# A change to a kernel

A Trainium2 kernel in raw Bass. Each change is traced through the code before it is run; then its result is given, and at the end why.

## The inputs

From the reference program:

~~~python
D_MODEL = 1024
BATCH = 1
SEQ = 1024
DEPTH = 1
D_MIX = D_MODEL
D_REC = D_MIX // 2
N_REC_BLOCKS = 8
REC_BLOCK = D_REC // N_REC_BLOCKS
CONV_WIDTH = 4
RGLRU_C = 8.0
D_ATT = D_MIX - D_REC
HEAD_DIM = 64
N_HEADS = D_ATT // HEAD_DIM
Q_BLOCK = 128
D_IN_PROJ = 2 * D_REC + 3 * D_ATT + N_HEADS
N_EXPERTS = 32
TOP_K = 4
D_EXPERT = D_MODEL
SWIGLU_LIMIT = 7.0
SWIGLU_ALPHA = 1.702
EXPERT_BLOCK = 128
EPS = 1e-6
kernel_name = "hybrid_rglru_fox_moe_layer"
_drawn_inputs = setup_inputs
def setup_inputs(seed: int = 0) -> dict:
    key = jax.random.key(seed)
    ks = jax.random.split(key, 24)
    f32 = jnp.float32
    L = DEPTH
    def nrm(k, shape, scale):
        return jax.random.normal(k, shape, f32) * scale
    a0 = jax.random.uniform(ks[9], (L, D_REC), f32, 0.9, 0.999)
    sig = a0 ** (1.0 / RGLRU_C)
    rg_lambda = jnp.log(sig) - jnp.log1p(-sig)
    return {
        "x": nrm(ks[0], (BATCH, SEQ, D_MODEL), 1.0),
        "ln1_w": 1.0 + nrm(ks[1], (L, D_MODEL), 0.02),
        "w_in": nrm(ks[2], (L, D_MODEL, D_IN_PROJ), D_MODEL ** -0.5),
        "conv_w": nrm(ks[3], (L, CONV_WIDTH, D_REC), CONV_WIDTH ** -0.5),
        "conv_b": nrm(ks[4], (L, D_REC), 0.02),
        "w_rg_a": nrm(ks[5], (L, N_REC_BLOCKS, REC_BLOCK, REC_BLOCK), REC_BLOCK ** -0.5),
        "b_rg_a": nrm(ks[6], (L, D_REC), 0.02),
        "w_rg_i": nrm(ks[7], (L, N_REC_BLOCKS, REC_BLOCK, REC_BLOCK), REC_BLOCK ** -0.5),
        "b_rg_i": nrm(ks[8], (L, D_REC), 0.02),
        "rg_lambda": rg_lambda,
        "b_forget": jax.random.uniform(ks[10], (L, N_HEADS), f32, 1.0, 4.0),
        "q_norm_w": 1.0 + nrm(ks[11], (L, HEAD_DIM), 0.02),
        "k_norm_w": 1.0 + nrm(ks[12], (L, HEAD_DIM), 0.02),
        "rec_out_norm_w": 1.0 + nrm(ks[13], (L, D_REC), 0.02),
        "attn_out_norm_w": 1.0 + nrm(ks[14], (L, D_ATT), 0.02),
        "w_out": nrm(ks[15], (L, D_MIX, D_MODEL), D_MIX ** -0.5),
        "ln2_w": 1.0 + nrm(ks[16], (L, D_MODEL), 0.02),
        "w_router": nrm(ks[17], (L, D_MODEL, N_EXPERTS), D_MODEL ** -0.5),
        "b_router": nrm(ks[18], (L, N_EXPERTS), 0.01),
        "w_gate_up": nrm(ks[19], (L, N_EXPERTS, D_MODEL, 2 * D_EXPERT), D_MODEL ** -0.5),
        "b_gate_up": nrm(ks[20], (L, N_EXPERTS, 2 * D_EXPERT), 0.02),
        "w_down": nrm(ks[21], (L, N_EXPERTS, D_EXPERT, D_MODEL), D_EXPERT ** -0.5),
        "b_down": nrm(ks[22], (L, N_EXPERTS, D_MODEL), 0.02),
    }
def setup_inputs(seed=0):
    import zlib
    import numpy as np
    out = dict(_drawn_inputs(seed))
    spreads = {}
    factors = {'b_rg_a': 4.714,
     'b_rg_i': 4.983,
     'q_norm_w': 2.759,
     'k_norm_w': 2.759,
     'b_gate_up': 6.825,
     'b_down': 7.832}
    for name, (base, spread) in spreads.items():
        noise = np.random.default_rng([zlib.crc32(name.encode()), seed]).standard_normal(out[name].shape)
        drawn = base * np.exp(spread * noise) if base else spread * noise
        out[name] = __import__('jax').numpy.asarray(drawn.astype(out[name].dtype))
    for name, factor in factors.items():
        out[name] = (out[name] * factor).astype(out[name].dtype)
    return out
~~~

## The kernel

This version passes the check below. Parts that the changes do not touch are left out, as marked.

~~~python
from contextlib import ExitStack
import concourse.bass as bass
from concourse import mybir
P = 128
D = 1024
S = 1024
T = S // P
KT = D // P
DR = 512
CT = DR // P
H, HD = 8, 64
TAPS = 4
# ... lines 13 to 18 left out
EPS = 1e-6
# ... lines 20 to 25 left out
KIB = 1024
# ... lines 27 to 30 left out
        self.eng, self.sem, self.n = eng, sem, 0
# ... lines 32 to 35 left out
def stage_a(nc, m, a):
    with ExitStack() as ctx:
        def at(name, shape, dt, off):
            return nc.alloc_sbuf_tensor_at("A_" + name, shape, dt, offset=m.base + off)
        def sem(name):
            m.done_sems.append(nc.alloc_semaphore(name="A_" + name))
            return m.done_sems[-1]
        def psum(name, shape):
            return ctx.enter_context(nc.psum_tensor("A_" + name, shape, F32))
# ... lines 45 to 62 left out
        square = at("square", [P, S], F32, o)
# ... lines 64 to 110 left out
        qk_s, sq_s, ms_mm, ms_s, rs_s, qkn_s = (sem(n) for n in ("qk_s", "sq_s", "ms_mm", "ms_s", "rs_s", "qkn_s"))
        tables, hi_s, mid_s, rest_s, rs_mm = (sem(n) for n in ("tables", "hi_s", "mid_s", "rest_s", "rs_mm"))
# ... lines 113 to 142 left out
        def _(pool):
# ... lines 144 to 152 left out
            for row, src in ((40, a.q_norm_w), (41, a.k_norm_w)):
                for half in range(2):
                    pool.dma_start(prm_rows[row:row + 1, half * HD:(half + 1) * HD], src).then_inc(prm_in, 16)
            pool.dma_start(bf[:], a.b_forget[0:1, :].to_broadcast([P, H])).then_inc(wf_in, 16)
# ... lines 157 to 189 left out
        def _(act):
            step = Chain(act, act_step)
            def split_hi(n):
                act.wait_ge(w_in_s[n % 3], 16 * (n // 3 + 1))
                if n < 16:
                    if n >= 2:
                        act.wait_ge(proj_s, n - 1)
                    act.activation(w_hi[n % 2][:], w_st[n % 3][:], ACT.Copy).then_inc(whi_s, 1)
                else:
                    if n == 16:
                        act.wait_ge(rec_s, CT)
                    act.activation(v_hi[:, :, (n - 16) * P:(n - 15) * P], w_st[n % 3][:], ACT.Copy).then_inc(whi_s, 1)
# ... lines 202 to 206 left out
            def root(t):
                act.wait_ge(rstd_pre, t + 1)
                act.activation(rstd[:, t:t + 1], ss[:, t:t + 1], ACT.Sqrt).then_inc(rstd_ok, 1)
            def h_part(g):
                half, k = g // KT, g % KT
                act.wait_ge(turned, g + 1)
                act.activation(h_hi[:, k, half * 512:(half + 1) * 512], p_g[g % 2][:, g // 2 % 2, :], ACT.Copy,
                               scale=ln1[:, k:k + 1]).then_inc(h_hi_s, 1)
# ... lines 215 to 231 left out
            def recur(c):
# ... lines 233 to 245 left out
                act.activation(rgate[:], rgate[:], ACT.Tanh, scale=decay_pos[:, c:c + 1]).then_inc(tanh_s, 1)
                act.activation(denom[:], decay[:], ACT.Square).then_inc(tanh_s, 1)
                act.wait_ge(var_s, c + 1)
                act.activation(denom[:], denom[:], ACT.Sqrt).then_inc(sqrt_s, 1)
            for n in range(16):
# ... lines 251 to 254 left out
                if n < 8 and n % 2 == 0:
# ... lines 256 to 258 left out
                    act.activation(u_pad[:, TAPS - 1:TAPS - 1 + S], pin, ACT.Copy).then_inc(u_s, 1)
                    if n == 0:
# ... lines 261 to 265 left out
                        act.activation(zexp[:, 0:CT], zabs[:, 0:CT], ACT.Exp, scale=-1.0).then_inc(lam_exp, 1)
# ... lines 267 to 274 left out
                else:
# ... lines 276 to 278 left out
                    act.activation(m.qk[:, j, :], pin, ACT.Copy).then_inc(qk_s, 1)
                    act.wait_ge(qk_s, j + 1)
                    act.activation(square[:], m.qk[:, j, :], ACT.Square).then_inc(sq_s, 1)
# ... lines 282 to 290 left out
                    if j == 1:
                        act.wait_ge(lam_abs, 2)
                        act.activation(zexp, zabs, ACT.Exp, scale=-1.0).then_inc(lam_exp, 1)
# ... lines 294 to 296 left out
                    elif j == 6:
                        act.wait_ge(rec_ms, 1)
                        act.activation(rec_rs[:], rec_rs[:], ACT.Sqrt).then_inc(rec_root, 1)
# ... lines 300 to 304 left out
            act.wait_ge(ms_s, 1)
            act.activation(rs[:], rs[:], ACT.Sqrt).then_inc(rs_s, 1)
            act.wait_ge(rs_s, 1)
            act.activation(rs_b[0:NR, :], rs[:], ACT.Copy).then_inc(hi_s, 1)
            act.wait_ge(rest_s, 1)
            act.activation(rs_b[32:32 + NR, :], rs[:], ACT.Copy).then_inc(mid_s, 1)
            act.wait_ge(c_zero, 1)
            act.wait_ge(c_s, 1)
            act.activation(m.c_b[0:H, :], c_row[:], ACT.Copy).then_inc(c_hi_s, 1)
            for t in range(T):
                act.wait_ge(v_mm, t + 1)
                act.activation(m.v[:, t, :], p_in[(t // 2) % 2][:, t % 2, :], ACT.Copy).then_inc(v_act, 1)
                if t == 0:
                    act.wait_ge(c_rest, 1)
                    act.activation(m.c_b[32:32 + H, :], c_row[:], ACT.Copy).then_inc(c_mid_s, 1)
        @block.vector
        def _(dve):
# ... lines 322 to 327 left out
            def log1p_exp(w, turn):
                e, one, diff, mask, log = (q[:, 0:w] for q in (zexp, zone, zdiff, zmask, zlog))
                dve.wait_ge(lam_exp, turn)
                dve.tensor_scalar(one, e, 1.0, None, ALU.add).then_inc(lam_one, 1)
                dve.wait_ge(lam_one, turn)
# ... lines 333 to 338 left out
                dve.wait_ge(lam_log, turn)
                step(dve.tensor_tensor(log, log, diff, ALU.mult))
                step(dve.tensor_tensor(log, log, mask, ALU.add))
            def mean(t):
                dve.wait_ge(squared, t + 1)
                step(dve.tensor_scalar(ss[:, t:t + 1], ss[:, t:t + 1], 1.0 / D, EPS, ALU.mult, ALU.add))
                dve.reciprocal(ss[:, t:t + 1], ss[:, t:t + 1]).then_inc(rstd_pre, 1)
# ... lines 346 to 381 left out
            def norm_qk(j):
                dve.wait_ge(rs_mm, j + 1)
# ... lines 384 to 386 left out
            def forget():
                dve.wait_ge(f_turned, 1)
                zz = z.rearrange("p (t h) -> p t h", h=H)
                dve.tensor_tensor(zz, p_g[1][:, 1, 0:T * H].rearrange("p (t h) -> p t h", h=H),
                                  bf[:].unsqueeze(1).to_broadcast([P, T, H]), ALU.add).then_inc(z_s, 1)
# ... lines 392 to 405 left out
            for n in range(16):
# ... lines 407 to 442 left out
                elif n == 13:
                    dve.wait_ge(rec_mm, 1)
                    step(dve.tensor_scalar(rec_rs[:], p_g[1][:].rearrange("p a b -> p (a b)"), EPS, None, ALU.add))
                    dve.reciprocal(rec_rs[:], rec_rs[:]).then_inc(rec_ms, 1)
# ... lines 447 to 457 left out
            dve.reciprocal(rs[:], rs[:]).then_inc(ms_s, 1)
# ... lines 459 to 473 left out
        def _(pe):
# ... lines 475 to 480 left out
            pe.transpose(p_g[1][:, 1, 0:50], prm_rows[0:50, :], m.ident[0:50, 0:50]).then_inc(prm_mm, 1)
            def turn(g):
                half, k = g // KT, g % KT
                pe.wait_ge(normed, 4 * half + 4)
                if g == 3:
                    pe.wait_ge(prm_s, 1)
                if g >= 4:
                    pe.wait_ge(h_lo_s, g - 3)
                for t in range(4):
                    ins = pe.transpose(p_g[g % 2][:, g // 2 % 2, t * P:(t + 1) * P],
                                       x_rows[:, 4 * half + t, k * P:(k + 1) * P], m.ident[:])
                ins.then_inc(turned, 1)
# ... lines 493 to 508 left out
            def mean_squares(j):
# ... lines 510 to 512 left out
                for g in range(QG):
                    ins = pe.matmul(p_g[0][32 * g:32 * g + NR, 0, 0:QW], m.head_cols[:, NR - 2 - 2 * j:2 * NR - 2 - 2 * j],
                                    square[:, g * QW:(g + 1) * QW], start=j == 0, stop=j == 2 * CT - 1)
                ins.then_inc(ms_mm, 1)
            def rec_squares():
                pe.wait_ge(rec_add, CT - 1)
                for half in range(2):
                    ins = pe.matmul(p_g[1][:, half, :], m.rec_ones[:], rec_all[:, half * 512:(half + 1) * 512],
                                    start=True, stop=True)
                ins.then_inc(rec_mm, 1)
            def spread_root(j):
# ... lines 524 to 531 left out
                ins.then_inc(rs_mm, 1)
            def gates(c):
# ... lines 534 to 539 left out
                for half in range(2):
                    for g, w in enumerate((wa, wi)):
                        for b in range(2):
                            r, o_ = slice(b * HD, (b + 1) * HD), (b + g) % 2 * HD
                            ins = pe.matmul(p_g[g][o_:o_ + HD, half, :], w[r, c, :],
                                            conv[c % 2][r, half * 512:(half + 1) * 512], start=True, stop=True)
                ins.then_inc(rg_mm, 1)
            for g in range(KT):
                turn(g)
            for k in range(KT):
                turn(KT + k)
# ... lines 551 to 568 left out
            for t in range(T):
                ins = pe.transpose(p_g[1][:, 1, t * H:(t + 1) * H], f_t[:, t * P:(t + 1) * P], m.ident[0:H, 0:H])
# ... lines 571 to 581 left out
            for t in range(T):
                ins = pe.transpose(p_g[1][0:H, t // 4, (t % 4) * P:(t % 4 + 1) * P], m.logf[:, t * H:(t + 1) * H],
                                   m.ident[:])
# ... lines 585 to 601 left out
def stage_b(nc, m, a):
    with ExitStack() as ctx:
        def at(name, shape, dt, off):
            return nc.alloc_sbuf_tensor_at("B_" + name, shape, dt, offset=m.base + off)
        def sem(name):
            return ctx.enter_context(nc.semaphore("B_" + name))
# ... lines 608 to 614 left out
        row_inv = at("row_inv", [P, T * H], F32, 202 * KIB + 512)
        probs_s = [at(f"probs_s{i}", [P, S // 2], F32, (160 + 2 * i) * KIB) for i in range(2)]
        square = at("square", [P, CT, 2 * P], F32, 196 * KIB)
        p_s = [ctx.enter_context(nc.psum_tensor(f"B_p_s{i}", [P, S], F32)) for i in range(2)]
        p_t = ctx.enter_context(nc.psum_tensor("B_p_t", [P, S], F32))
        p_o = [ctx.enter_context(nc.psum_tensor(f"B_p_o{i}", [P, DR], F32)) for i in range(2)]
# ... lines 621 to 627 stand in the diff
        NS = 4 * NU
        blocks = [(T - 1 - q, q) for q in range(T // 2)]
        def where(n):
            u, e = n // 4, n % 4
            return blocks[u // 4][e // 2], 2 * (u % 4) + e % 2
        def tile_of(n):
            u, e = n // 4, n % 4
            return (slim if e >= 2 else wide)[(2 * u + e % 2) % 3]
        def last_use(n):
            e, q = n % 4, 2 * (n // 4) + n % 2 - 3
            return None if q < 0 else 4 * (q // 2) + q % 2 + (2 if e >= 2 else 0)
        def turned_of(n):
            return (probs_s if n % 4 >= 2 else probs_t)[n % 2]
# ... lines 641 to 646 stand in the diff
            if h < 2:
                return [p_s[h][:, 0:512], p_s[h][:, 512:S]]
            return [p_t[:, 0:512], p_t[:, 512:S]] if h % 2 == 0 else [p_o[0][:], p_o[1][:]]
        block = ctx.enter_context(nc.Block())
        @block.sync
        def _(sp):
            for k in range(KT - 2):
                if k:
                    sp.wait_ge(wo_in, 16 * k)
                if k == 5:
                    sp.wait_ge(cs_mm, H)
                sp.dma_start(wo_raw[:, k, :], a.w_out[0, k * P:(k + 1) * P, :]).then_inc(wo_in, 16)
        @block.tensor
        def _(pe):
            def spread(h):
                if h >= 4:
                    if h - 2 in BY_DVE:
                        pe.wait_ge(cs_dve, BY_DVE[h - 2])
                    else:
                        pe.wait_ge(cs_act, BY_ACT[h - 2])
                for half, out in enumerate(spread_home(h)):
                    ins = pe.matmul(out, m.sel[:, h:h + 1].to_broadcast([3 * 32, P]),
                                    m.c_b[:, half * 512:(half + 1) * 512], start=True, stop=True)
                ins.then_inc(cs_mm, 1)
            def score_pair(n):
                i, h = where(n)
# ... lines 673 to 678 stand in the diff
                        r = slice(e * HD, (e + 1) * HD)
                        pe.matmul(p_s[e][:, c0:c1], m.qk[r, h // 2, i * P:(i + 1) * P],
                                  m.qk[r, CT + h // 2, c0:c1], start=True, stop=True)
                for e in range(2):
                    pe.matmul(p_s[e][:, L - P:L], m.ident_b[:], m.mask_b[:], start=False, stop=True,
# ... lines 684 to 714 stand in the diff
                                        turned_of(n + e)[:, b * P:(b + 1) * P], start=b == 0, stop=b == i,
                                        skip_group_check=True)
                ins.then_inc(pv_mm, 1)
            def sums(q):
# ... lines 719 to 726 stand in the diff
            pe.wait_ge(cs_dve, BY_DVE[0])
            pe.wait_ge(cs_act, BY_ACT[1])
            score_pair(0)
# ... lines 730 to 734 left out
            for u in range(NU):
                n = 4 * u
                if u + 1 < NU:
                    score_pair(n + 4)
# ... lines 739 to 752 stand in the diff
        def _(act):
            def key_rows(h):
                act.wait_ge(cs_mm, h + 1)
                for half, src in enumerate(spread_home(h)):
                    ins = act.activation(c_key[:, h, half * 512:(half + 1) * 512], src, ACT.Copy)
                ins.then_inc(cs_act, 1)
            def exps(n):
                L = P * (where(n)[0] + 1)
# ... lines 761 to 772 stand in the diff
                    act.wait_ge(sum_mm, q)
                for side in range(2):
                    act.activation(square[:, :, side * P:(side + 1) * P], m.att[:, :, rows_of(q, side)],
# ... lines 776 to 778 left out
            exps(0)
            exps(1)
            key_rows(5)
# ... lines 782 to 797 stand in the diff
                    act.activation(m.wo_hi[:, k, :], wo_raw[:, k, :], ACT.Copy).then_inc(wo_hi_s, 1)
                if u % 4 == 0 and u:
                    squares(u // 4 - 1)
            squares(T // 2 - 1)
        @block.vector
        def _(dve):
# ... lines 804 to 809 left out
            def subtract(n):
                i, h = where(n)
                L = P * (i + 1)
                dve.wait_ge(score_mm, n + 1)
                if n < 16:
                    if h in BY_DVE:
                        dve.wait_ge(cs_dve, BY_DVE[h])
# ... lines 817 to 823 stand in the diff
                dve.wait_ge(score_s, n + 1)
# ... lines 825 to 853 stand in the diff
            key_rows(4)
# ... lines 855 to 863 stand in the diff
                if u:
                    out_rows(u - 1, 1)
                keep_turned(n + 1)
# ... lines 867 to 883 stand in the diff
            return nc.alloc_sbuf_tensor_at("C_" + name, shape, dt, offset=m.base + off)
        def sem(name):
            return ctx.enter_context(nc.semaphore("C_" + name))
# ... lines 887 to 891 left out
        br_row = at("br_row", [P, E_], F32, 61 * KIB)
        h2t = [at(f"h2t{i}", [P, KT, P], F32, (96 + 4 * i) * KIB) for i in range(2)]
        x2 = [at(f"x2{i}", [P, D], F32, (104 + 4 * i) * KIB) for i in range(2)]
# ... lines 895 to 908 stand in the diff
        h2_s, h2_mm, h2t_s, log_mm, log_s = (sem(n) for n in ("h2_s", "h2_mm", "h2t_s", "log_mm", "log_s"))
        sum_out = [sem(f"sum_out{i}") for i in range(2)]
        x2_out, h2_out = [sem(f"x2_out{i}") for i in range(2)], [sem(f"h2_out{i}") for i in range(2)]
# ... lines 912 to 914 left out
        def _(sp):
            for i in range(2):
                k = KT - 2 + i
                sp.dma_start(wo_raw[:, k, :], a.w_out[0, k * P:(k + 1) * P, :]).then_inc(wo_in[i], 16)
            sp.dma_start(ln2_row[:], a.ln2_w[0:1, :].to_broadcast([P, D])).then_inc(in_s, 16)
            sp.dma_start(w_router[:], a.w_router[0].rearrange("(k p) n -> p k n", p=P)).then_inc(in_s, 16)
            sp.dma_start(br_row[:], a.b_router[0:1, :].to_broadcast([P, E_])).then_inc(in_s, 16)
# ... lines 922 to 955 left out
            step(pool.memset(m.limit[:, 0:1], float(CHUNK)))
            pool.memset(m.ones_f[:], 1.0).then_inc(tables, 1)
        @block.scalar
# ... lines 959 to 965 stand in the diff
                act.wait_ge(wo_in[i], 16)
                act.activation(m.wo_hi[:, k, :], wo_raw[:, k, :], ACT.Copy).then_inc(wo_hi_s, 1)
            for g in range(2 * CT):
                c, half = g % CT, g // CT
                r = slice(half * 512, (half + 1) * 512)
                act.wait_ge(att_n, g + 1)
                act.activation(mix_hi[:, CT + c, r], m.att[:, c, r], ACT.Copy).then_inc(mix_hi_s, 1)
            for t in range(T):
# ... lines 974 to 982 left out
                act.activation(x2_rs[:, t:t + 1], x2_ss[:, t:t + 1], ACT.Sqrt).then_inc(x2_ok, 1)
# ... lines 984 to 986 left out
                act.activation(h2t[t % 2][:, 0:4, :].rearrange("p k n -> p (k n)"), p_m[0][:], ACT.Copy).then_inc(h2t_s, 1)
                act.activation(h2t[t % 2][:, 4:8, :].rearrange("p k n -> p (k n)"), p_m[1][:], ACT.Copy).then_inc(h2t_s, 1)
        @block.vector
        def _(dve):
            step = Chain(dve, dve_step)
# ... lines 992 to 1003 stand in the diff
                        dve.wait_ge(wo_hi_s, i + 1)
                        dve.tensor_tensor(m.wo_lo[:, k, :], wo_raw[:, k, :], f32(m.wo_hi[:, k, :]),
                                          ALU.subtract).then_inc(wo_lo_s, 1)
                for c in range(CT):
                    dve.wait_ge(mix_hi_s, CT + 4 * half + c + 1)
                    dve.tensor_tensor(mix_lo[:, CT + c, r], m.att[:, c, r], f32(mix_hi[:, CT + c, r]),
                                      ALU.subtract).then_inc(mix_lo_s, 1)
            dve.wait_ge(in_s, 48)
            def logits(t):
# ... lines 1013 to 1019 left out
                step(dve.tensor_tensor(m.picked[:, q, :], m.iota_e[:].unsqueeze(1).to_broadcast([P, TOPK, E_]),
                                       m.idx_f[:, q].unsqueeze(2).to_broadcast([P, TOPK, E_]), ALU.is_equal))
                step(dve.tensor_reduce(m.chosen[:, t, :], m.picked[:, q, :].rearrange("p k e -> p e k"), AX.X, ALU.add))
                step(dve.tensor_copy(m.chosen_b[:, t, :], m.chosen[:, t, :]))
            for t in range(T):
# ... lines 1025 to 1029 left out
                dve.tensor_tensor(x2[t % 2][:], p_o[t % 2][:], x_res[t % 2][:], ALU.add).then_inc(x2_s, 1)
                dve.wait_ge(x2_sq, t + 1)
                step(dve.tensor_scalar(x2_ss[:, t:t + 1], x2_ss[:, t:t + 1], 1.0 / D, EPS, ALU.mult, ALU.add))
                dve.reciprocal(x2_ss[:, t:t + 1], x2_ss[:, t:t + 1]).then_inc(x2_pre, 1)
# ... lines 1034 to 1043 left out
        def _(pe):
            def part(t, ks):
                r = slice(t * P, (t + 1) * P)
                for half in range(2):
                    w = slice(half * 512, (half + 1) * 512)
                    for k in ks:
                        if t == 0 and k < CT:
                            pe.wait_ge(mix_lo_s, k + 1)
                        o_ = p_o[t % 2][:, w]
# ... lines 1053 to 1060 left out
            def att_part(t):
                if t == 0:
                    pe.wait_ge(wo_lo_s, 2)
                pe.wait_ge(mix_lo_s, 3 * CT if t >= 4 else 2 * CT)
                part(t, range(CT, 2 * CT)).then_inc(out_mm, 1)
            def turn(t):
                pe.wait_ge(h2_s, t + 1)
                if t:
                    pe.wait_ge(h2t_s, 2 * t)
                for k in range(KT):
                    ins = pe.transpose(p_m[k // 4][:, (k % 4) * P:(k % 4 + 1) * P], h2[t % 2][:, k * P:(k + 1) * P],
                                       m.ident[:])
                ins.then_inc(h2_mm, 1)
            def route(t):
# ... lines 1075 to 1077 left out
                elif t == 0:
                    pe.wait_ge(in_s, 48)
                for k in range(KT):
# ... lines 1081 to 1086 stand in the diff
                elif t >= 2:
                    rec_part(t)
                att_part(t)
                if t:
                    turn(t - 1)
# ... lines 1092 to 1094 left out
            turn(T - 1)
            route(T - 1)
def stage_d(nc, m, a):
# ... lines 1098 to 1102 left out
    with ExitStack() as ctx:
        place = [16 * NSLOT * KIB]
        gaps = [(112 * KIB, 124 * KIB), (144 * KIB, 152 * KIB)]
        def at(name, shape, dt):
            n = 4
            for s_ in shape[1:]:
                n *= s_
            off = place[0]
            for lo, hi in gaps:
                if off < hi and off + n > lo:
                    off = hi
            place[0] = off + -(-n // 64) * 64
            assert place[0] <= 186 * KIB - 8 * KIB or off >= 181 * KIB or place[0] <= 180 * KIB
            return nc.alloc_sbuf_tensor_at("D_" + name, shape, dt, offset=m.base + off)
        def sem(name):
            return ctx.enter_context(nc.semaphore("D_" + name))
# ... lines 1119 to 1170 left out
        def _(act):
# ... lines 1172 to 1174 left out
            act.activation(m.bias[:], p_b[:, 0:24, :].rearrange("p j e -> p e j"), ACT.Copy).then_inc(bias_s, 1)
        @block.vector
        def _(dve):
            step = Chain(dve, dve_step)
            dve.tensor_tensor(ex[:], m.top8[:, :, 0:TOPK], m.top8[:, :, 0:1].to_broadcast([P, T, TOPK]),
# ... lines 1180 to 1182 left out
            step(dve.tensor_tensor(four[:], cnt[:].unsqueeze(1).to_broadcast([P, S // CHUNK, E_]),
                                   m.fulls[:].unsqueeze(2).to_broadcast([P, S // CHUNK, E_]), ALU.is_ge))
# ... lines 1185 to 1187 left out
            step(dve.tensor_tensor(over[:], rem[:].unsqueeze(1).to_broadcast([P, NV + 1, E_]),
                                   m.limit[:].unsqueeze(2).to_broadcast([P, NV + 1, E_]), ALU.is_gt))
# ... lines 1190 to 1213 left out
            step(dve.tensor_tensor(past_full[:], p_pos[:], full_rows[:].unsqueeze(1).to_broadcast([P, T, E_]), ALU.is_ge))
            step(dve.tensor_tensor(place_in[:], p_pos[:], base_full[:].unsqueeze(1).to_broadcast([P, T, E_]), ALU.add))
            step(dve.tensor_tensor(past_full[:], past_full[:], jump[:].unsqueeze(1).to_broadcast([P, T, E_]), ALU.mult))
            step(dve.tensor_tensor(place_in[:], place_in[:], past_full[:], ALU.add))
            step(dve.tensor_tensor(slot_of[:].rearrange("p (t k) e -> p t k e", k=TOPK),
                                   m.picked[:].rearrange("p (t k) e -> p t k e", k=TOPK),
                                   place_in[:].unsqueeze(2).to_broadcast([P, T, TOPK, E_]), ALU.mult))
# ... lines 1221 to 1226 left out
            for g in range(TK // GROUP):
                w = slice(GROUP * g, GROUP * (g + 1))
                dve.tensor_tensor(one_lo[:, w, :], m.iota_lo[:].unsqueeze(1).to_broadcast([P, GROUP, P]),
# ... lines 1230 to 1252 left out
        def _(pe):
# ... lines 1254 to 1267 left out
            pe.matmul(p_eid[0:1, :], eid[:], m.ident[:], start=True, stop=True).then_inc(eid_mm, 1)
# ... lines 1269 to 1284 left out
def stage_e(nc, m, a, fast):
# ... lines 1286 to 1300 left out
    with ExitStack() as ctx:
        def at(name, shape, dt, off):
            return nc.alloc_sbuf_tensor_at(tag + "_" + name, shape, dt, offset=m.base + off)
        def sem(name):
            return ctx.enter_context(nc.semaphore(tag + "_" + name))
# ... lines 1306 to 1332 left out
        p_g, p_u, p_d, p_t = ([ctx.enter_context(nc.psum_tensor(f"{tag}_{n}{i}", [P, 2, 256], F32)) for i in range(2)]
# ... lines 1334 to 1348 left out
        def blocks(w):
# ... lines 1350 to 1480 left out
        def _(act):
            def split_hi(c):
                act.activation(w_hi[c % RI][:], staged(c % NG), ACT.Copy, scale=SW).then_inc(hi_s, 1)
# ... lines 1484 to 1490 left out
            def y_part(i, j, nb):
# ... lines 1492 to 1495 left out
                for b in range(nb):
                    ins = act.activation(y_rows[:, b, j * CW:(j + 1) * CW], p_t[j % 2][:, b, :], ACT.Copy,
                                         scale=gates[:, b:b + 1])
# ... lines 1499 to 1546 left out
        def _(dve):
# ... lines 1548 to 1575 left out
            def run():
# ... lines 1577 to 1583 left out
                def body(i, w):
# ... lines 1585 to 1631 left out
                    if fast:
                        for g in range(2 * blocks(w)):
# ... lines 1634 to 1655 left out
        def _(pe):
            def turn_rows(i, g, w, free):
# ... lines 1658 to 1660 left out
                for q in range(4):
                    k = 4 * (g % 2) + q
                    ins = pe.transpose(p_t[g % 2][:, q // 2, (q % 2) * P:(q % 2 + 1) * P],
                                       rows[:, g // 2, k * P:(k + 1) * P], m.ident[:])
                ins.then_inc(x_mm, x_step(w))
            def turn_y(i, j, w):
                nb = blocks(w)
# ... lines 1668 to 1673 left out
                for b in range(nb):
                    for h in range(2):
                        ins = pe.transpose(p_t[j % 2][:, b, h * P:(h + 1) * P],
                                           y_t[:, 2 * j + h, b * P:(b + 1) * P], m.ident[:])
                ins.then_inc(y_mm, 1)
            n_items = count(pe)
            def run():
                for g in range(NP):
                    turn_rows(0, g, CHUNK, lambda: pe.wait_ge(x_out_s, g - 1) if g >= 2 else None)
                def body(i, w):
                    def split_chunk(c, banks):
                        for h in range(2):
                            for k in range(KT):
# ... lines 1687 to 1689 left out
                                pe.matmul(o_, wh, x_hi[:, k, 0:w], start=h == 0 and k == 0, stop=False,
                                          skip_group_check=True)
                                pe.matmul(o_, wh, x_lo[:, k, 0:w], start=False, stop=False, skip_group_check=True)
                                ins = pe.matmul(o_, wl, x_hi[:, k, 0:w], start=False, stop=k == KT - 1,
                                                skip_group_check=True)
                        ins.then_inc(gu_mm, 1)
                    def whole_chunk(c, banks, x, k0=0, k1=KT):
                        for h in range(2):
                            for k in range(k0, k1):
                                ins = pe.matmul(banks[:, h, 0:w], staged(c)[:, k, h * P:(h + 1) * P], x[:, k, 0:w],
                                                start=h == 0 and k == 0, stop=k == KT - 1, skip_group_check=True)
# ... lines 1701 to 1717 left out
                    for j in range(4):
# ... lines 1719 to 1722 left out
                        if j == 0:
# ... lines 1724 to 1730 left out
                            for g in range(2, 2 * blocks(w)):
                                turn_rows(i + 1, g, w, lambda: pe.wait_ge(x_out_s, NP * (i + 1) + g - 1))
                        elif j == 1:
# ... lines 1734 to 1761 left out
def build(nc, a, stages="ABCDEF"):
# ... lines 1763 to 1765 left out
    def at(name, shape, dt, off):
        return nc.alloc_sbuf_tensor_at(name, shape, dt, offset=m.base + off)
    m.qk = at("qk", [P, 2 * CT, S], F32, 64 * KIB)
# ... lines 1769 to 1775 stand in the diff
    m.ident = at("ident", [P, P], F32, o)
    m.ident_b = at("ident_b", [P, P], BF16, o + 512)
    m.head_cols = at("head_cols", [P, 8 * CT - 2], F32, o + 768)
    m.rec_ones = at("rec_ones", [P, P], F32, o + 1280)
# ... lines 1780 to 1819 left out
    m.row_sum = at("row_sum", [P, T * H], F32, o + 2304)
# ... lines 1821 to 1860 left out
~~~

## The check

Each version is built for the chip and then run in the instruction-level simulator with its race detector on. The run must end, and the outputs must be finite and agree with the reference within bounds. A version can fail by a data race, a semaphore race, a deadlock, NaN or inf, wrong values, a read of memory that it has not written, or a refusal by the build. The simulator fills memory that was never written with NaN and refuses most reads of bytes that still belong to an earlier tile.

## Change 1, to the kernel above

~~~diff
--- before.py
+++ after.py
@@ -621,7 +621,8 @@
         cs_mm, cs_dve, cs_act = sem("cs_mm"), sem("cs_dve"), sem("cs_act")
         score_mm, score_s, neg_s, exp_s = sem("score_mm"), sem("score_s"), sem("neg_s"), sem("exp_s")
         turn_mm, turn_act, turn_dve, pv_mm = sem("turn_mm"), sem("turn_act"), sem("turn_dve"), sem("pv_mm")
-        raw_s, wo_in, wo_hi_s, wo_lo_s = sem("raw_s"), sem("wo_in"), sem("wo_hi_s"), sem("wo_lo_s")
+        wo_in, wo_hi_s, wo_lo_s = sem("wo_in"), sem("wo_hi_s"), sem("wo_lo_s")
+        norm_act, norm_dve = sem("norm_act"), sem("norm_dve")
         inv_s, out_s, sq_s, sum_mm, ms_s = sem("inv_s"), sem("out_s"), sem("sq_s"), sem("sum_mm"), sem("ms_s")
         dve_step = sem("dve_step")
         NU = T // 2 * H // 2
@@ -641,6 +642,12 @@
         def rows_of(q, side):
             i = blocks[q][side]
             return slice(i * P, (i + 1) * P)
+        def out_at(side):
+            return 2 * P * side
+        def home_of(n):
+            return p_o[1] if n % 4 >= 2 else p_t
+        def turned_no(n):
+            return n - n % 4 + (1, 3, 2, 4)[n % 4]
         BY_DVE = {0: 1, 4: 2, 6: 3}
         BY_ACT = {1: 1, 2: 2, 3: 3, 5: 4, 7: 5}
         def spread_home(h):
@@ -673,6 +680,9 @@
                 L = P * (i + 1)
                 if n:
                     pe.wait_ge(score_s, n)
+                u = n // 4
+                if n % 4 == 0 and u % 4 == 3 and u > 4:
+                    pe.wait_ge(ms_s, (u - 2) // 4)
                 for c0 in range(0, L, 512):
                     c1 = min(c0 + 512, L)
                     for e in range(2):
@@ -684,31 +694,34 @@
                               skip_group_check=True).then_inc(score_mm, 1)
             def turn(n):
                 i, h = where(n)
-                pe.wait_ge(exp_s, n + 1)
-                if n:
-                    if (n - 1) % 2:
-                        pe.wait_ge(turn_dve, n // 2)
-                    else:
-                        pe.wait_ge(turn_act, (n + 1) // 2)
+                if n % 4:
+                    pe.wait_ge(norm_act, 3 * (n // 4) + n % 4)
                 else:
+                    pe.wait_ge(norm_dve, n // 4 + 1)
+                u, e = n // 4, n % 4
+                if e == 0 and u:
+                    pe.wait_ge(turn_dve, 2 * u - 1)
+                elif e == 1:
+                    pe.wait_ge(turn_act, 2 * u + 1)
+                elif e == 2 and u:
+                    pe.wait_ge(turn_dve, 2 * u)
+                elif e == 3:
+                    pe.wait_ge(turn_act, 2 * u + 2)
+                elif e == 0:
                     pe.wait_ge(cs_dve, BY_DVE[6])
+                else:
+                    pe.wait_ge(cs_act, BY_ACT[7])
                 for b in range(i + 1):
-                    ins = pe.transpose(p_t[:, b * P:(b + 1) * P], tile_of(n)[:, b * P:(b + 1) * P], m.ident[:])
+                    ins = pe.transpose(home_of(n)[:, b * P:(b + 1) * P], tile_of(n)[:, b * P:(b + 1) * P], m.ident[:])
                 ins.then_inc(turn_mm, 1)
             def weigh(u, side):
                 n, q = 4 * u + 2 * side, u // 4
                 i, h = where(n)
                 pe.wait_ge(turn_act, 2 * u + 1 + side)
                 pe.wait_ge(turn_dve, 2 * u + 1 + side)
-                pe.wait_ge(inv_s, u + 1)
-                if u:
-                    pe.wait_ge(out_s, 2 * u - 1 + side)
-                elif side == 0:
-                    pe.wait_ge(cs_act, BY_ACT[7])
-                o = 2 * P * side
-                for e in range(2):
-                    pe.matmul(p_o[0][e * HD:(e + 1) * HD, o + P:o + 2 * P],
-                              row_inv[:, n + e:n + e + 1].to_broadcast([P, HD]), m.ident[:], start=True, stop=True)
+                if u or side:
+                    pe.wait_ge(out_s, 2 * u + side)
+                o = out_at(side)
                 for b in range(i + 1):
                     for e in range(2):
                         ins = pe.matmul(p_o[0][e * HD:(e + 1) * HD, o:o + P], m.v[:, b, (h + e) * HD:(h + e + 1) * HD],
@@ -719,8 +732,10 @@
                 pe.wait_ge(sq_s, 2 * q + 2)
                 if q:
                     pe.wait_ge(ms_s, q)
-                for c in range(CT):
-                    ins = pe.matmul(p_o[1][:, 0:2 * P], m.rec_ones[:], square[:, c, :], start=c == 0, stop=c == CT - 1)
+                for side in range(2):
+                    for c in range(CT):
+                        ins = pe.matmul(p_s[0][:, 512 + side:513 + side], square[:, c, side * P:(side + 1) * P],
+                                        m.rec_ones[:, 0:1], start=c == 0, stop=c == CT - 1, skip_group_check=True)
                 ins.then_inc(sum_mm, 1)
             for h in range(4):
                 spread(h)
@@ -739,14 +754,14 @@
                 turn(n)
                 if u:
                     weigh(u - 1, 1)
+                turn(n + 2)
                 turn(n + 1)
                 if u + 1 < NU:
                     score_pair(n + 6)
-                turn(n + 2)
-                weigh(u, 0)
                 turn(n + 3)
                 if u % 4 == 1 and u > 4:
                     sums(u // 4 - 1)
+                weigh(u, 0)
             weigh(NU - 1, 1)
             sums(T // 2 - 1)
         @block.scalar
@@ -761,12 +776,17 @@
                 act.wait_ge(neg_s, n + 1)
                 act.activation(tile_of(n)[:, 0:L], tile_of(n)[:, 0:L], ACT.Exp, bias=neg_top[:, n:n + 1],
                                accum_out=m.row_sum[:, n:n + 1]).then_inc(exp_s, 1)
+            def normal(n):
+                L = P * (where(n)[0] + 1)
+                act.wait_ge(inv_s, 2 * (n // 4) + 1 + n % 4 // 2)
+                act.activation(tile_of(n)[:, 0:L], tile_of(n)[:, 0:L], ACT.Copy, scale=row_inv[:, n:n + 1]
+                               ).then_inc(norm_act, 1)
             def keep_turned(n):
                 L = P * (where(n)[0] + 1)
-                act.wait_ge(turn_mm, n + 1)
+                act.wait_ge(turn_mm, turned_no(n))
                 if n >= 4:
                     act.wait_ge(pv_mm, 2 * (n // 4) - 1 + n % 4 // 2)
-                act.activation(turned_of(n)[:, 0:L], p_t[:, 0:L], ACT.Copy).then_inc(turn_act, 1)
+                act.activation(turned_of(n)[:, 0:L], home_of(n)[:, 0:L], ACT.Copy).then_inc(turn_act, 1)
             def squares(q):
                 act.wait_ge(out_s, 8 * q + 8)
                 if q:
@@ -782,16 +802,19 @@
             key_rows(7)
             exps(2)
             exps(3)
+            normal(1)
             for u in range(NU):
                 n = 4 * u
+                normal(n + 2)
+                normal(n + 3)
                 keep_turned(n)
+                keep_turned(n + 2)
                 if u + 1 < NU:
                     exps(n + 4)
                     exps(n + 5)
-                keep_turned(n + 2)
-                if u + 1 < NU:
                     exps(n + 6)
                     exps(n + 7)
+                    normal(n + 5)
                 if u % 2 and u // 2 < KT - 2:
                     k = u // 2
                     act.wait_ge(wo_in, 16 * (k + 1))
@@ -817,7 +840,7 @@
                     else:
                         dve.wait_ge(cs_act, BY_ACT[h])
                 if last_use(n) is not None:
-                    dve.wait_ge(turn_mm, last_use(n) + 1)
+                    dve.wait_ge(turn_mm, turned_no(last_use(n)))
                 dve.tensor_tensor_reduce(out=tile_of(n)[:, 0:L], in0=p_s[n % 2][:, 0:L], in1=c_key[:, h, 0:L],
                                          scale=1.0, scalar=-3.0e38, op0=ALU.subtract, op1=ALU.max,
                                          accum_out=top[:, n:n + 1]).then_inc(score_s, 1)
@@ -825,29 +848,28 @@
                 dve.tensor_scalar(neg_top[:, n:n + 1], top[:, n:n + 1], -1.0, None, ALU.mult).then_inc(neg_s, 1)
             def keep_turned(n):
                 L = P * (where(n)[0] + 1)
-                dve.wait_ge(turn_mm, n + 1)
+                dve.wait_ge(turn_mm, turned_no(n))
                 if n >= 4:
                     dve.wait_ge(pv_mm, 2 * (n // 4) - 1 + n % 4 // 2)
-                dve.tensor_copy(turned_of(n)[:, 0:L], p_t[:, 0:L]).then_inc(turn_dve, 1)
-            def inverse(u):
-                dve.wait_ge(exp_s, 4 * u + 4)
-                dve.reciprocal(row_inv[:, 4 * u:4 * u + 4], m.row_sum[:, 4 * u:4 * u + 4]).then_inc(inv_s, 1)
+                dve.tensor_copy(turned_of(n)[:, 0:L], home_of(n)[:, 0:L]).then_inc(turn_dve, 1)
+            def inverse(n):
+                dve.wait_ge(exp_s, n + 2)
+                dve.reciprocal(row_inv[:, n:n + 2], m.row_sum[:, n:n + 2]).then_inc(inv_s, 1)
+            def normal(n):
+                L = P * (where(n)[0] + 1)
+                dve.wait_ge(inv_s, 2 * (n // 4) + 1)
+                dve.tensor_scalar(tile_of(n)[:, 0:L], tile_of(n)[:, 0:L], row_inv[:, n:n + 1], None,
+                                  ALU.mult).then_inc(norm_dve, 1)
             def out_rows(u, side):
-                o = 2 * P * side
+                o = out_at(side)
                 dve.wait_ge(pv_mm, 2 * u + 1 + side)
-                dve.tensor_copy(m.att[:, u % 4, rows_of(u // 4, side)], p_o[0][:, o:o + P]).then_inc(raw_s, 1)
-                dve.wait_ge(raw_s, 2 * u + 1 + side)
-                dve.tensor_tensor(m.att[:, u % 4, rows_of(u // 4, side)], m.att[:, u % 4, rows_of(u // 4, side)],
-                                  p_o[0][:, o + P:o + 2 * P], ALU.mult).then_inc(out_s, 1)
+                dve.tensor_copy(m.att[:, u % 4, rows_of(u // 4, side)], p_o[0][:, o:o + P]).then_inc(out_s, 1)
             def mean(q):
                 dve.wait_ge(sum_mm, q + 1)
                 for side in range(2):
-                    ins = dve.tensor_scalar(m.att_ms[:, rows_of(q, side)], p_o[1][:, side * P:(side + 1) * P], EPS, None,
-                                            ALU.add)
+                    i = blocks[q][side]
+                    ins = dve.tensor_scalar(m.att_ms[:, i:i + 1], p_s[0][:, 512 + side:513 + side], EPS, None, ALU.add)
                 ins.then_inc(ms_s, 1)
-                dve.wait_ge(ms_s, q + 1)
-                for side in range(2):
-                    step(dve.reciprocal(m.att_ms[:, rows_of(q, side)], m.att_ms[:, rows_of(q, side)]))
             key_rows(0)
             subtract(0)
             subtract(1)
@@ -855,9 +877,11 @@
             subtract(2)
             subtract(3)
             key_rows(6)
+            inverse(0)
+            normal(0)
             for u in range(NU):
                 n = 4 * u
-                inverse(u)
+                inverse(n + 2)
                 if u + 1 < NU:
                     subtract(n + 4)
                     subtract(n + 5)
@@ -867,17 +891,21 @@
                 if u + 1 < NU:
                     subtract(n + 6)
                     subtract(n + 7)
+                    inverse(n + 4)
+                    normal(n + 4)
+                keep_turned(n + 3)
+                if u % 4 == 1 and u > 4:
+                    mean(u // 4 - 1)
                 out_rows(u, 0)
-                keep_turned(n + 3)
                 if u % 2 and u // 2 < KT - 2:
                     k = u // 2
                     dve.wait_ge(wo_hi_s, k + 1)
                     dve.tensor_tensor(m.wo_lo[:, k, :], wo_raw[:, k, :], f32(m.wo_hi[:, k, :]),
                                       ALU.subtract).then_inc(wo_lo_s, 1)
-                if u % 4 == 1 and u > 4:
-                    mean(u // 4 - 1)
             out_rows(NU - 1, 1)
             mean(T // 2 - 1)
+            dve.wait_ge(ms_s, T // 2)
+            step(dve.reciprocal(m.att_ms[:], m.att_ms[:]))
 def stage_c(nc, m, a):
     with ExitStack() as ctx:
         def at(name, shape, dt, off):
@@ -895,14 +923,14 @@
         h2 = [at(f"h2{i}", [P, D], F32, (128 + 4 * i) * KIB) for i in range(2)]
         sm = at("sm", [P, 64], F32, 200 * KIB)
         x2_ss, x2_rs = (sm[:, 8 * i:8 * i + 8] for i in range(2))
-        att_rs = at("att_rs", [P, S], F32, 104 * KIB)
+        att_rs = at("att_rs", [P, T], F32, 104 * KIB)
         wo_raw = at("wo_raw", [P, KT, D], F32, 168 * KIB)
         att_w = m.prm[:, 46:50]
         p_m = [ctx.enter_context(nc.psum_tensor(f"C_p_m{i}", [P, 512], F32)) for i in range(2)]
         p_o = [ctx.enter_context(nc.psum_tensor(f"C_p_o{i}", [P, D], F32)) for i in range(2)]
         p_l = [ctx.enter_context(nc.psum_tensor(f"C_p_l{i}", [P, E_], F32)) for i in range(2)]
         in_s, x_in = sem("in_s"), [sem(f"x_in{i}") for i in range(2)]
-        att_ok, att_n = sem("att_ok"), sem("att_n")
+        att_ok, att_n, rs_mm = sem("att_ok"), sem("att_n"), sem("rs_mm")
         wo_in, wo_hi_s, wo_lo_s = [sem(f"wo_in{i}") for i in range(2)], sem("wo_hi_s"), sem("wo_lo_s")
         mix_hi_s, mix_lo_s = sem("mix_hi_s"), sem("mix_lo_s")
         out_mm, x2_s, x2_sq, x2_pre, x2_ok = (sem(n) for n in ("out_mm", "x2_s", "x2_sq", "x2_pre", "x2_ok"))
@@ -959,7 +987,8 @@
         def _(act):
             for g in range(CT):
                 act.activation(mix_hi[:, g, :], m.rec[:, g, :], ACT.Copy).then_inc(mix_hi_s, 1)
-            act.activation(att_rs[:], m.att_ms[:], ACT.Sqrt).then_inc(att_ok, 1)
+                if g == 1:
+                    act.activation(att_rs[:], m.att_ms[:], ACT.Sqrt).then_inc(att_ok, 1)
             act.wait_ge(att_ok, 1)
             for i in range(2):
                 k = KT - 2 + i
@@ -992,12 +1021,12 @@
             for c in range(CT):
                 dve.wait_ge(mix_hi_s, c + 1)
                 dve.tensor_tensor(mix_lo[:, c, :], m.rec[:, c, :], f32(mix_hi[:, c, :]), ALU.subtract).then_inc(mix_lo_s, 1)
-            dve.wait_ge(att_ok, 1)
             for half in range(2):
                 r = slice(half * 512, (half + 1) * 512)
+                dve.wait_ge(rs_mm, half + 1)
                 for c in range(CT):
                     dve.scalar_tensor_tensor(out=m.att[:, c, r], in0=m.att[:, c, r], scalar=att_w[:, c:c + 1],
-                                             in1=att_rs[:, r], op0=ALU.mult, op1=ALU.mult).then_inc(att_n, 1)
+                                             in1=p_m[half][:], op0=ALU.mult, op1=ALU.mult).then_inc(att_n, 1)
                 if half == 0:
                     for i in range(2):
                         k = KT - 2 + i
@@ -1081,6 +1110,12 @@
                     ins = pe.matmul(p_l[t % 2][:], h2t[t % 2][:, k, :], w_router[:, k, :], start=k == 0, stop=k == KT - 1)
                 ins.then_inc(log_mm, 1)
             rec_part(0)
+            pe.wait_ge(att_ok, 1)
+            for t in range(T):
+                ins = pe.matmul(p_m[t // 4][:, t % 4 * P:(t % 4 + 1) * P], att_rs[:, t:t + 1].to_broadcast([P, P]), m.ident[:],
+                                start=True, stop=True)
+                if t % 4 == 3:
+                    ins.then_inc(rs_mm, 1)
             for t in range(T):
                 if t == 0:
                     rec_part(1)
@@ -1769,7 +1804,7 @@
     m.v = at("v", [P, T, DR], F32, 96 * KIB)
     m.rec = at("rec", [P, CT, S], F32, 112 * KIB)
     m.att = at("att", [P, CT, S], F32, 32 * KIB)
-    m.att_ms = at("att_ms", [P, S], F32, 164 * KIB)
+    m.att_ms = at("att_ms", [P, T], F32, 164 * KIB)
     m.wo_hi = at("wo_hi", [P, KT, D], F32R, 136 * KIB)
     m.wo_lo = at("wo_lo", [P, KT, D], F32R, 168 * KIB)
     o = 204 * KIB
~~~

### Trace

1. The hunks, in order.
- Semaphores: `raw_s` goes; `norm_act`, `norm_dve` come.
- Helpers `out_at`, `home_of` (e<2 to `p_t`, e>=2 to `p_o[1]`), `turned_no`.
- `score_pair` gains a wait on `ms_s`.
- `turn` gets new waits and destination; `weigh` drops the `row_inv` matmuls and `inv_s`, `cs_act` waits.
- `sums` moves to `p_s[0]` columns 512 and 513.
- PE order becomes turn(n), weigh(u-1,1), turn(n+2), turn(n+1), score_pair(n+6), turn(n+3), sums, weigh(u,0).
- ACT gains `normal` and is reordered; `keep_turned` uses `turned_no`.
- DVE gains `inverse(n)`, `normal(n)`, a one-copy `out_rows`, a column `mean` and one final reciprocal.
- Stage C: `att_rs` is `[P, T]`, semaphore `rs_mm`, an earlier Sqrt, eight broadcast matmuls into `p_m`, and scaling from `p_m[half]`.
- `m.att_ms` shrinks to `[P, T]`.

2. Does `turned_no` match the PE order? It adds (1,3,2,4) for e=0..3. PE turns e=0, 2, 1, 3, giving turn_mm 4u+1, 4u+2, 4u+3, 4u+4. They agree. `subtract(5)` has last_use 0 and waits for 1; `subtract(7)` has last_use 2 and waits for 2; `subtract(n+4)` has last_use n-3 and waits for 4(u-1)+3, the previous unit's e=1. Each names the turn that last read the tile.

3. Do the `normal` counts match? ACT issues normal(1), then per unit n+2, n+3, n+5, so tile 4u+e is number 3u+e, the value in `pe.wait_ge(norm_act, 3 * (n // 4) + n % 4)`. DVE normalises only e=0, number u+1. Inverses come as inverse(4u), number 2u+1, and inverse(4u+2), number 2u+2. ACT waits for `2 * (n // 4) + 1 + n % 4 // 2`: normal(1) for 1, normal(2) for 2, normal(5) for 3. All fit.

4. Is the tile complete when scaled in place? `inverse` waits exp_s n+2, so both Exps and their `accum_out` have landed. ACT's wait on `inv_s` therefore also covers its own earlier Exp, and DVE's normal waits for its own `inv_s`. The later subtract into the tile waits for the turn, which waited for the scaling. A per-partition `scale` with Copy has a working example in `h_part`.

5. Is a transpose home overwritten before its reader ends? ACT keeps e=0 then e=2 (turn_act 2u+1, 2u+2); DVE keeps e=1 then e=3 (turn_dve 2u+1, 2u+2). Turn e=0 waits turn_dve 2u-1, the previous e=1 on `p_t`. Turn e=2 waits 2u, the previous e=3 on `p_o[1]`. Turns e=1 and e=3 wait turn_act 2u+1 and 2u+2. At u=0, e=0 waits `BY_DVE[6]` for `p_t`, and e=2 falls to the last else, `BY_ACT[7]`. That last wait precedes weigh(0,0) on PE and so also frees `p_o[0]`. Slim tiles have L at most 512, which fits `p_o[1]`.

6. `p_o[0]` is one bank shared by both sides. The PSUM page of the Trainium skill says any two engines on one bank and quadrant collide, even at disjoint columns. weigh(u,side) waits out_s 2u+side, which is every earlier `out_rows`. The next weigh waits for this one's copy. Within a weigh, e=0 and e=1 occupy different quadrants, so `start` at b=0 does not clear the other group. Turned buffers: keep_turned(4u) waits pv_mm 2u-1, namely weigh(u-1,0); keep_turned(4u+2) waits 2u. Correct.

7. Does `sums` collide with scores in `p_s[0]`'s second bank? At u=5, score_pair(24) writes that bank; score_pair(26) waits score_s 26, so its readers are over. score_pair(26) has i=1, L=256 and stays in the first bank, as do the readers subtract(26) and (27). sums(0) writes columns 512 and 513, each group finishing before the next `start`. The next wide pair is 28, unit 7, which waits ms_s (7-2)//4=1, so mean(0) has read. Unit 11 waits 2 and unit 15 waits 3; mean(2) comes at u=13. sums(3) follows score_pair(62), which waited score_s 62. No overlap.

8. Shapes of the sum: stationary `square[:, c, side*P...]` is 128 by 128, moving `rec_ones[:, 0:1]` is one column, and the output `[128,1]` is the row mean. Blocks (7,0), (6,1), (5,2), (4,3) fill all eight `att_ms` columns. The final reciprocal waits ms_s 4. Each mean increments on its second instruction; VectorE's queue is strict FIFO, and three of the first-column writes are followed by further waited work. The last pair relies on in-order completion behind the second write's increment.

9. Can the new order cycle? Middle trip u:
- PE score_pair(n+4) needs subtract(n+3), from the previous unit.
- DVE subtract(n+5) needs turn(n), which needs norm_dve u+1, already issued.
- weigh(u-1,1) needs out_rows(u-1,0), at the previous unit's end.
- turn(n+2) needs ACT normal(n+2), first in ACT's trip, and inverse(n+2), first in DVE's.
- turn(n+1) needs keep_turned(n) on ACT, which needs turn(n) and pv_mm 2u-1.
- DVE keep_turned(n+1) needs that turn; then subtract(n+6), (n+7), then inverse(n+4), which needs exps(n+5), reached after ACT keep_turned(n+2).
- turn(n+3) needs only turn_act 2u+2 and norm_act 3u+3; DVE keep_turned(n+3) follows.
- weigh(u,0) needs out_s 2u, given by out_rows(u-1,1), earlier in DVE's trip.

At u=5, mean(0) stands before out_rows(5,0), and sums(0) before weigh(5,0), so the orders match. squares(0), at ACT's u=4, needs out_s 8, given in DVE's u=4. At the end, squares(3) needs out_s 32, from out_rows(15,1). No cycle. At u=0, norm_dve 1 comes from normal(0), before the loop. PE lines 730 to 734 are left out and unchanged.

10. Stage C values: `att_rs[:, t:t+1]` broadcast as stationary against `ident` gives out[m,j]=att_rs[j,t], the root of row tP+j in every partition. Columns t%4*128 of `p_m[t//4]` match the 512-column half. The increments at t=3 and t=7 make rs_mm 1 and 2. DVE reads `p_m[0]` while PE writes `p_m[1]`, a different bank. The multiply has one PSUM tensor input, which is legal. Later starts in the bank clear bits and not data.

11. Stage C reuse: `att_rs` lies at 104 KiB under `x2[0]`. DVE writes `x2[0]` after waiting rs_mm 2, so PE's reads are over. turn(0) overwrites `p_m` after h2_s 1, which descends from x2, behind the scaling on DVE. `att_ms` at 164 KiB overlaps `wo_hi` k=7; ACT still waits `att_ok` before that write. In stage B `wo_hi` stops at k=5, 160 KiB, and `probs_s` ends at 164 KiB. PE waits `att_ok` after rec_part(0), whose inputs need no `rs_mm`: DVE's `mix_lo` loop comes first. PSUM stays at 8 banks in both stages.

12. Weighing: no count, bank or tile lacked an order. The riskiest new access is `sums` in the score bank, closed before by score_pair(n+6)'s `pe.wait_ge(score_s, n)` and after by `pe.wait_ge(ms_s, (u - 2) // 4)`. What remains is the unseen lines and builder rules for a one-column fp32 matmul. The forecast is a pass.

Verdict before the run: it passes the check (chance of passing: 88 in 100).

### Result

The version passed the check. It also gave the right result on a Trainium2 chip.

## Why change 1 passed

A near version failed with a data race:

~~~text
PsumBankConflict: PSUM bank conflict (core 0): DVE READ(B_p_o0) and the earlier PE WRITE(B_p_o0) both use PSUM bank 6, partitions 0-31, and nothing orders them: the earlier instruction is PE instruction #1272 and engine DVE is only synchronized with PE instructions through #1257.
Prior Instruction I-2339 :  PE Matmult wait:S[B_turn_dve]>=2 out=[dt.float32@B_p_o0_set+256:[[512, 64], [1, 128]]] in=[dt.float32@B_probs_s0_2211_set:[[512, 128], [1, 128]], dt.float32@v_50_set:[[4096, 128], [1, 64]]] start_tensor_calc=True stop_tensor_calc=True tile_size=(128, 64) tile_position=(0, 0) 
[cut]
~~~

From that version to this one (the hunks that bear on the fault; 4 others are left out):

~~~diff
--- before.py
+++ after.py
@@ -681,4 +681,7 @@
                 if n:
                     pe.wait_ge(score_s, n)
+                u = n // 4
+                if n % 4 == 0 and u % 4 == 3 and u > 4:
+                    pe.wait_ge(ms_s, (u - 2) // 4)
                 for c0 in range(0, L, 512):
                     c1 = min(c0 + 512, L)
@@ -717,6 +720,6 @@
                 pe.wait_ge(turn_act, 2 * u + 1 + side)
                 pe.wait_ge(turn_dve, 2 * u + 1 + side)
-                if u:
-                    pe.wait_ge(out_s, 2 * u - 1 + side)
+                if u or side:
+                    pe.wait_ge(out_s, 2 * u + side)
                 o = out_at(side)
                 for b in range(i + 1):
@@ -732,5 +735,5 @@
                 for side in range(2):
                     for c in range(CT):
-                        ins = pe.matmul(p_o[0][:, P + side:P + side + 1], square[:, c, side * P:(side + 1) * P],
+                        ins = pe.matmul(p_s[0][:, 512 + side:513 + side], square[:, c, side * P:(side + 1) * P],
                                         m.rec_ones[:, 0:1], start=c == 0, stop=c == CT - 1, skip_group_check=True)
                 ins.then_inc(sum_mm, 1)
~~~

The place most easily broken is `p_o[0]`. Both sides of `weigh` write this one bank, and DVE reads it in `out_rows`. `if u or side: pe.wait_ge(out_s, 2 * u + side)` keeps it right. Before `weigh(u, side)` exactly 2u+side `out_rows` precede it, so PE waits for every earlier read of the bank.

The near version had `if u: pe.wait_ge(out_s, 2 * u - 1 + side)`. That leaves `weigh(0, 1)` with no `out_s` wait, and every `out_s` wait from unit 1 on asks for one copy too few; `weigh(0, 0)` has no earlier copy to wait for. The message shows it: the PE matmul waits `B_turn_dve>=2`, which is 2·0+1+1, and writes `B_p_o0_set+256`, which is `out_at(1)`. The message does not name the DVE read, but it must be `out_rows(0, 0)`, at columns 0 to 127 of the same bank: in stage B DVE reads `p_o[0]` first there, and `out_rows(0, 1)` waits `pv_mm` 2, which would have ordered it behind this matmul.

The deciding rule is in the PSUM page of the Trainium skill: two engines on one bank and quadrant collide, even at disjoint columns. The message's first sentence names the bank and the partitions, and no columns.

The sums also left `p_o[0]` for `p_s[0]` columns 512 and 513. There `score_pair` waits `ms_s` 1, 2 and 3 at units 7, 11 and 15, after `mean(0)`, `mean(1)` and `mean(2)`. The sums without that wait are not run.

The trace in hindsight. The forecast was right. Step 6 decided it: it applied the rule for bank and quadrant to both sides of `p_o[0]` and matched `out_s` 2u+side to every earlier `out_rows`. Step 7 closed the score bank, and step 9 matched the order of sums, means and weighs on PE and DVE. The pass settles step 12's doubt whether the build accepts the one-column fp32 matmul; the chip's right result answers it for the hardware. Step 9 crossed the left-out PE lines 730 to 734, and said so.

To carry over. When a change keeps two half-bank outputs in one PSUM bank, count for each TensorE write every earlier read of the whole bank by another engine, the other half's included, and check that the wait value covers them all from the first trip on.
